# A change to a kernel

A Trainium2 kernel in Tile. Each change is traced through the code before it is run; then its result is given, and at the end why.

## The inputs

From the reference program:

~~~python
D_MODEL = 1024
BATCH = 1
SEQ = 512
DEPTH = 1
POOL_WINDOWS = (2, 4, 8, 16)
POOL_GROUPS = len(POOL_WINDOWS)
POOL_WIDTH = D_MODEL
POOL_GROUP = POOL_WIDTH // POOL_GROUPS
SGU_CHUNK = 128
SGU_WIDTH = D_MODEL
SGU_HEADS = 8
SGU_HEAD_DIM = SGU_WIDTH // SGU_HEADS
N_BRANCHES = 2
IN_WIDTH = POOL_WIDTH + 2 * SGU_WIDTH + N_BRANCHES * D_MODEL
D_FF = 2816
CONV_WIDTH = 3
PLE_DIM = 256
EPS = 1e-6
DEPTH_2 = 2
N_MIXERS = 2
A_HEADS = 16
A_KV_HEADS = 2
A_HEAD_DIM = 64
WINDOW = 128
BLOCK = 128
NUM_BUCKETS = 32
MAX_DISTANCE = 128
B_HEADS = 16
Q_LORA = 256
KV_LORA = 128
QK_NOPE = 64
QK_ROPE = 32
V_DIM = 64
ROPE_BASE = 10000.0
NEG = -1e30
N_A_LAYERS = (DEPTH_2 + 1) // 2
N_B_LAYERS = DEPTH_2 // 2
A_IN_COLS = (A_HEADS + 2 * A_KV_HEADS) * A_HEAD_DIM
B_IN_COLS = Q_LORA + KV_LORA + QK_ROPE
_drawn_inputs = setup_inputs
def setup_inputs(seed=0):
    out = dict(first_inputs(seed))
    for name, value in second_inputs(seed + 1).items():
        if name != "x":
            out[name + "_2"] = value
    return out
def setup_inputs(seed=0):
    import zlib
    import numpy as np
    out = dict(_drawn_inputs(seed))
    spreads = {}
    factors = {'sgu_norm': 8.0,
     'b_spatial': 3.188,
     'conv_b': 3.411,
     'ple_norm': 6.614,
     'a_q_gain_2': 6.822,
     'a_k_gain_2': 6.367,
     'a_sinks_2': 3.137,
     'b_q_norm_2': 8.0,
     'b_kv_norm_2': 5.158,
     'b_q_gain_2': 8.0,
     'b_k_gain_2': 7.998}
    for name, (base, spread) in spreads.items():
        noise = np.random.default_rng([zlib.crc32(name.encode()), seed]).standard_normal(out[name].shape)
        drawn = base * np.exp(spread * noise) if base else spread * noise
        out[name] = __import__('jax').numpy.asarray(drawn.astype(out[name].dtype))
    for name, factor in factors.items():
        out[name] = (out[name] * factor).astype(out[name].dtype)
    return out
~~~

## The kernel

This version passes the check below. Parts that the changes do not touch are left out, as marked.

~~~python
from contextlib import ExitStack
import fractions
import math
import numpy as np
import concourse.bass as bass
import concourse.tile as tile
from concourse import mybir
F32 = mybir.dt.float32
F32R = mybir.dt.float32r
BF16 = mybir.dt.bfloat16
I32 = mybir.dt.int32
AF = mybir.ActivationFunctionType
ALU = mybir.AluOpType
AX = mybir.AxisListType
PSUM = bass.MemoryType.PSUM
DRAM = bass.MemoryType.DRAM
P = 128
S = 512
D = 1024
KD = D // P
DFF = 2816
KF = DFF // P
EPS = 1e-6
WINDOWS = (2, 4, 8, 16)
NEG = -1e30
CH = 1024
AHEAD = 3
FW = 528
NPS = 4
WINDOW = 3413.0
LAG_A = 2
LAG_B = 2
INV_2PI = 159154943091895335768883763372514362034459645740456448747667344
TURN = []
# ... lines 35 to 38 left out
def _blocks(w, ks, c0, c1):
    return [w[k * P:(k + 1) * P, c0:c1] for k in ks]
def _cat(parts):
    return np.concatenate(parts, axis=1)
def pack_mixer(a):
    w = a["w_in"][0]
    out = []
    def proj(c0):
        out.append(_cat(_blocks(w, range(KD), c0, c0 + P)))
    def pool(g):
        wp = a["w_pool"][0][g]
        out.append(_cat([b for m in range(2) for b in _blocks(wp, range(2), m * P, (m + 1) * P)]))
    for g in range(4):
# ... lines 52 to 54 left out
        if g:
            pool(g - 1)
    pool(3)
    for j in range(KD):
        out.append(_cat(_blocks(a["w_branch_a"][0], range(KD), j * P, (j + 1) * P)))
# ... lines 60 to 74 left out
def pack_up_down(wa, wb, wd):
    out = []
    def pair(j):
        for w in (wa, wb):
            out.append(_cat(_blocks(w, range(KD), j * P, (j + 1) * P)))
    def down(half):
        bl = [b for m in range(KD) for b in _blocks(wd, range(half * 11, half * 11 + 11), m * P, (m + 1) * P)]
        for i in range(0, len(bl), 8):
            out.append(_cat(bl[i:i + 8]))
    for j in range(12):
# ... lines 85 to 90 left out
def pack_conv(a):
    w = a["w_up"][0]
    return pack_up_down(w[:, :DFF], w[:, DFF:], a["w_down"][0])
def pack_ple(a):
    out = []
    for j in range(KD):
        out.append(_cat(_blocks(a["w_ple"][0], range(2), j * P, (j + 1) * P)))
        out.append(_cat(_blocks(a["w_ple_gate"][0], range(KD), j * P, (j + 1) * P)))
    return out
def pack_ffn(which, i):
    def f(a):
        return pack_up_down(a[f"ffn{which}_wg_2"][i], a[f"ffn{which}_wu_2"][i], a[f"ffn{which}_wd_2"][i])
    return f
def pack_out(w):
    return [_cat(_blocks(w, range(4 * half, 4 * half + 4), j * P, (j + 1) * P)) for half in range(2) for j in range(KD)]
def pack_attn_a(a):
    w = a["a_w_in_2"][0]
    out = []
    for kk in range(2):
        out.append(_cat(_blocks(w, range(4 * kk, 4 * kk + 4), 1024, 1280)))
    wq = w[:, :1024].reshape(D, 2, 8, 64).transpose(0, 2, 1, 3).reshape(D, 1024)
    for c0 in range(0, 1024, 256):
        for kk in range(2):
            out.append(_cat(_blocks(wq, range(4 * kk, 4 * kk + 4), c0, c0 + 256)))
    wo = a["a_w_out_2"][0].reshape(2, 8, 64, D).transpose(1, 0, 2, 3).reshape(D, D)
    return out + pack_out(wo)
def pack_attn_b(a):
    w = a["b_w_in_2"][0]
    out = []
    for m in range(3):
        out.append(_cat(_blocks(w, range(KD), m * P, (m + 1) * P)))
    out.append(_cat(_blocks(w, range(KD), 384, 416)))
    for g in range(4):
        out.append(_cat(_blocks(a["b_w_uq_2"][0], range(2), g * 384, (g + 1) * 384)))
        out.append(_cat(_blocks(a["b_w_ukv_2"][0], range(1), g * 512, (g + 1) * 512)))
    return out + pack_out(a["b_w_out_2"][0])
def _cols(v):
    return np.ascontiguousarray(v.reshape(-1, P).T)
def _rows(v):
    return np.broadcast_to(v.reshape(1, -1), (P, v.size))
def pack_vecs(a):
# ... lines 132 to 159 left out
    off, n = {}, 0
    for k, v in parts.items():
        off[k] = n
        n += v.shape[1]
    return off, _cat(list(parts.values()))
def pack_consts():
# ... lines 166 to 170 left out
    parts = {
        "id": np.eye(P, dtype=np.float32),
        "ma": np.where((rel >= 0) & (rel < P), 0.0, NEG).astype(np.float32),
        "tri": (r[None, :] >= r[:, None]).astype(np.float32),
        "mb": np.where(r[None, :] <= r[:, None], 0.0, NEG).astype(np.float32),
        "th": np.tile(th, 4).reshape(P, 1),
# ... lines 177 to 180 left out
    off, n = {}, 0
    for k, v in parts.items():
        off[k] = n
        n += v.shape[1]
# ... lines 185 to 204 left out
class View:
    def __init__(self, base, shape, dtype, steps):
        self.base, self.shape, self.dtype, self.steps = base, shape, dtype, steps
    def _then(self, shape, name, *args, dtype=None, **kw):
        return View(self.base, list(shape), dtype or self.dtype, self.steps + [(name, args, kw)])
    def __getitem__(self, idx):
        ix = idx if isinstance(idx, tuple) else (idx,)
        shape = []
        for i, n in enumerate(self.shape):
            if i >= len(ix):
                shape.append(n)
            elif isinstance(ix[i], slice):
                shape.append(len(range(*ix[i].indices(n))))
        return self._then(shape, "__getitem__", idx)
    def bitcast(self, dt):
        return self._then(self.shape, "bitcast", dt, dtype=dt)
    def unsqueeze(self, d):
        return self._then(self.shape[:d] + [1] + self.shape[d:], "unsqueeze", d)
    def to_broadcast(self, shape):
        return self._then(shape, "to_broadcast", list(shape))
    def rearrange(self, pattern, **sizes):
        left, right = pattern.split("->")
        def terms(side):
            out, cur = [], None
            for w in side.replace("(", " ( ").replace(")", " ) ").split():
                if w == "(":
                    cur = []
                elif w == ")":
                    out.append(cur)
                    cur = None
                elif cur is None:
                    out.append([w])
                else:
                    cur.append(w)
            return out
        size = dict(sizes)
        for group, n in zip(terms(left), self.shape):
            known = math.prod(size.get(w, 1) for w in group)
            for w in group:
                size.setdefault(w, n // known)
        shape = [math.prod(size[w] for w in group) for group in terms(right)]
        return self._then(shape, "rearrange", pattern, **sizes)
    def real(self):
        r = self.base.real()
        for name, args, kw in self.steps:
            r = getattr(r, name)(*args, **kw)
        return r
class LazyTile(View):
    def __init__(self, pool, shape, dtype, name, tag, bufs):
        View.__init__(self, self, list(shape), dtype, [])
        self.pool, self.name, self.bufs = pool, name, bufs
        self.slot = (id(pool), tag)
        self.tile = None
        self.written, self.read = [], []
        self.left = 0
    def real(self):
        if self.tile is None:
            self.tile = self.pool.pool.tile(self.shape, self.dtype, name=self.name, tag=self.slot[1], bufs=self.bufs)
        return self.tile
class LazyPool:
    def __init__(self, pool, bufs, space):
        self.pool, self.bufs = pool, bufs
        self.pool_psum, self.is_dram = space == PSUM, space == DRAM
    def tile(self, shape, dtype, name, tag=None, bufs=None):
        return LazyTile(self, shape, dtype, name, tag or name, bufs or self.bufs)
class Instr:
    __slots__ = ("eng", "name", "args", "kw", "deps", "outs", "tiles", "cost", "lat", "new", "table", "n", "after",
                 "ready", "bytes", "key", "rows")
class Engine:
    def __init__(self, order, name):
        self.order, self.name = order, name
    def __getattr__(self, method):
        return lambda *a, **k: self.order.add(self.name, method, a, k)
class Order:
    LAT = 150.0
    TABLES = {AF.Gelu: "g", AF.Silu: "s", AF.Sin: "s", AF.Sigmoid: "d", AF.Exp: "e"}
    def __init__(self, nc):
        self.nc = nc
        self.ops = []
        self.bias = 0
        self.trace = None
        for e in ("tensor", "vector", "scalar", "gpsimd", "sync"):
            setattr(self, e, Engine(self, e))
    @staticmethod
    def _size(v):
        return math.prod(v.shape[1:])
    def _cost(self, o):
        kw, a = o.kw, o.args
        if o.name == "dma_start":
            return 60.0
        if o.eng == "tensor":
            if o.name == "transpose":
                return 107.0
            n = math.prod(kw["rhs"].shape[1:])
            dt = kw["rhs"].dtype
            if dt == F32R:
                return max(n / 2.4 + 0.5, 56.0)
            return 4 * (n / 2.4 + 2.5) if dt == F32 else max(n / 2.4 + 2.5, 27.0)
        out = kw["out"] if "out" in kw else a[0]
        src = kw.get("in_", kw.get("in0", out))
        n = max(self._size(out), self._size(src))
        psum = any(isinstance(v, View) and v.base.pool.pool_psum for v in list(kw.values()) + list(a))
        if o.eng == "scalar":
            extra = sum(isinstance(kw.get(k), View) for k in ("scale", "bias", "accum_out"))
            return n / 1.2 + 95 + 93 * extra
        if o.eng == "vector":
            if o.name == "memset":
                return 20.0
            if o.name == "reciprocal":
                return 6.3 * n + 70
            fast = o.name in ("tensor_copy", "tensor_scalar") and not psum
            return n / (1.92 if fast else 0.96) + 70
        if o.name == "memset":
            return 50.0
        return (3.4 if o.name == "tensor_copy" else 2.24) * n + 80
    def add(self, eng, name, args, kw):
        o = Instr()
        o.eng, o.name, o.args, o.kw = eng, name, args, kw
        o.n = len(self.ops)
        o.key = o.n + self.bias
        vals = list(args) + list(kw.values())
        outs = [kw[k] for k in ("out", "accum_out") if isinstance(kw.get(k), View)]
        if "out" not in kw and args and isinstance(args[0], View):
            outs.append(args[0])
        deps, o.new, o.tiles = set(), [], []
        bases = {}
        for v in vals:
            if isinstance(v, View):
                bases[id(v.base)] = v.base
        wr = {id(v.base) for v in outs}
        for i, b in bases.items():
            o.tiles.append(b)
            b.left += 1
            if not b.written and i in wr and not b.read:
                o.new.append(b)
            deps.update(b.written)
            if i in wr:
                deps.update(b.read)
                if b.pool.is_dram:
                    deps.difference_update(b.written)
                    b.written.append(o)
                else:
                    b.written, b.read = [o], []
            else:
                b.read.append(o)
        o.deps = deps
        o.table = self.TABLES.get(kw.get("func")) if eng == "scalar" else None
        o.cost = self._cost(o)
        o.rows = kw["rhs"].shape[0] / P if "rhs" in kw else 1.0
        o.bytes = 0
        if name == "dma_start":
            v = kw["out"] if isinstance(kw["out"], View) else kw["in_"]
            o.bytes = 4 * math.prod(v.shape)
        self.ops.append(o)
        return o
    def arrange(self):
        import heapq
        count, uses = {}, {}
        after = [[] for _ in self.ops]
        for o in self.ops:
            count[o.n] = len(o.deps)
            o.ready = 0.0
            for d in o.deps:
                after[d.n].append(o)
            for b in o.new:
                uses.setdefault(b.slot, []).append((o.key, b))
        fifo = {k: [b for _, b in sorted(v, key=lambda z: z[0])] for k, v in uses.items()}
        head = {k: 0 for k in fifo}
        free = {k: v[0].bufs for k, v in fifo.items()}
        engines = ("tensor", "vector", "scalar", "gpsimd", "sync")
        wait = {e: [] for e in engines}
        able = {e: [] for e in engines}
        clock = {e: 0.0 for e in engines}
        table, dma = None, 0.0
        warm, busy, window = False, 0.0, 0.0
        done = []
        events = []
        for o in self.ops:
            if not count[o.n]:
                heapq.heappush(wait[o.eng], (0.0, o.key, o.n))
        now, out = 0.0, []
        def fits(o):
            need = {}
            for b in o.new:
                need[b.slot] = need.get(b.slot, 0) + 1
            for k, c in need.items():
                if free[k] < c or any(b not in o.new for b in fifo[k][head[k]:head[k] + c]):
                    return False
            return True
        while len(out) < len(self.ops):
            progress = False
            while events and events[0][0] <= now:
                _, n, kind = heapq.heappop(events)
                progress = True
                for b in self.ops[n].tiles:
                    b.left -= 1
                    if not b.left:
                        free[b.slot] = free.get(b.slot, 0) + 1
            for e in engines:
                if clock[e] > now:
                    continue
                while wait[e] and wait[e][0][0] <= now:
                    _, k, n = heapq.heappop(wait[e])
                    heapq.heappush(able[e], (k, n))
                if not able[e]:
                    continue
                held, pick = [], None
                while able[e] and len(held) < 64:
                    k, n = heapq.heappop(able[e])
                    o = self.ops[n]
                    if (not o.new or fits(o)) and (e != "scalar" or o.table is None or o.table == table
                                                   or not any(self.ops[m].table is not None for _, m in held)):
                        if pick is None or (o.table == table and k < pick[0] + 150):
                            if pick is not None:
                                held.append(pick)
                            pick = (k, n)
                            if e != "scalar" or o.table is None or o.table == table:
                                break
                            continue
                    held.append((k, n))
                for h in held:
                    heapq.heappush(able[e], h)
                if pick is None:
                    continue
                o = self.ops[pick[1]]
                for b in o.new:
                    free[b.slot] -= 1
                    head[b.slot] += 1
                c = o.cost
                if e == "tensor":
                    while now >= window + WINDOW:
                        warm = busy > 0.6 * WINDOW
                        busy, window = 0.0, window + WINDOW
                    if not warm:
                        c *= 2
                    busy += c * o.rows
                if o.table is not None and o.table != table:
                    table = o.table
                    c += 1283.0
                clock[e] = now + c
                if self.trace is not None:
                    self.trace[o.n] = (now, now + c)
                end = now + c
                if o.bytes:
                    dma = max(dma, end + 600.0) + o.bytes / 368.0
                    end = dma + 1500.0
                out.append(o)
                heapq.heappush(events, (end, o.n, 0))
                for x in after[o.n]:
                    x.ready = max(x.ready, end + (0.0 if x.eng == o.eng == "tensor" else self.LAT))
                    count[x.n] -= 1
                    if not count[x.n]:
                        heapq.heappush(wait[x.eng], (x.ready, x.key, x.n))
                progress = True
            if len(out) == len(self.ops):
                break
            nxt = [t for t in [events[0][0] if events else None] + [clock[e] for e in engines]
                   + [wait[e][0][0] for e in engines if wait[e]] if t is not None and t > now]
            if not nxt:
                if progress:
                    continue
                stuck = [(e, self.ops[n].name, n, [b.name for b in self.ops[n].new]) for e in engines
                         for _, n in sorted(able[e])[:2]]
                raise RuntimeError(f"no order found: {stuck}")
# ... lines 469 to 471 left out
    def emit(self):
        def real(v):
            return v.real() if isinstance(v, View) else v
        for o in self.arrange():
            getattr(getattr(self.nc, o.eng), o.name)(*[real(a) for a in o.args],
                                                     **{k: real(v) for k, v in o.kw.items()})
class Weights:
    def __init__(self, nc, pool, flat, sizes):
        self.nc, self.pool, self.flat, self.sizes = nc, pool, flat, sizes
        self.off = 0
        self.made = 0
        self.used = 0
        self.ready = {}
    def _make(self):
        nc, i = self.nc, self.made
        n = self.sizes[i]
        raw = self.pool.tile([P, CH], F32, name="wr", tag="wr", bufs=3)[:, :n]
        h = self.pool.tile([P, CH], F32R, name="wh", tag="wh", bufs=AHEAD + 1)[:, :n]
        lo = self.pool.tile([P, CH], F32R, name="wl", tag="wl", bufs=AHEAD + 1)[:, :n]
        src = self.flat[self.off:self.off + P * n].rearrange("(p n) -> p n", p=P)
        first = i == 0
        step = n // 4 if first else n
        for o in range(0, n, step):
            c = slice(o, o + step)
            nc.sync.dma_start(out=raw[:, c], in_=src[:, c])
            nc.scalar.copy(out=h[:, c], in_=raw[:, c])
            (nc.vector if first else nc.gpsimd).tensor_tensor(out=lo[:, c], in0=raw[:, c], in1=h[:, c].bitcast(F32),
                                                              op=ALU.subtract)
        self.ready[i] = (h, lo)
        self.off += P * n
        self.made += 1
    def next(self, n):
        while self.made < len(self.sizes) and self.made <= self.used + AHEAD:
            self._make()
        assert self.sizes[self.used] == n, (self.used, self.sizes[self.used], n)
        r = self.ready.pop(self.used)
        self.used += 1
        return r
class Core:
    def __init__(self, ctx, tc, A, sizes, vo, co):
        self.tc, self.A = tc, A
        self.nc = nc = Order(tc.nc)
        def pool(name, bufs, space=None):
            kw = {} if space is None else {"space": space}
            return LazyPool(ctx.enter_context(tc.tile_pool(name=name, bufs=bufs, **kw)), bufs, space)
        self.cp = pool("c", 1)
        self.xp = pool("x", 1)
        self.wp = pool("w", 1)
        self.opp = pool("op", 22)
        self.fp = pool("f", 1)
        self.smp = pool("sm", 2)
        self.pp = pool("ps", 8, PSUM)
        self.dp = pool("dr", 1, DRAM)
        self.vo, self.co = vo, co
        self.vec = self.cp.tile([P, A["vec"].shape[1]], F32, name="vec")
        self.con = self.cp.tile([P, A["con"].shape[1]], F32, name="con")
        self.ones = self.cp.tile([P, P], F32, name="ones")
        self.mcol = self.cp.tile([P, 1], F32, name="mcol")
        self.x = [self.xp.tile([P, S], F32, name=f"x{j}") for j in range(KD)]
        self.W = Weights(nc, self.wp, A["w"], sizes)
        self.bg = []
    def start(self, x_in):
        nc, A = self.nc, self.A
        nc.sync.dma_start(out=self.vec, in_=A["vec"])
        for j in range(KD):
            nc.sync.dma_start(out=self.x[j], in_=x_in[j * P:(j + 1) * P, :])
            if j == 0:
                self.W._make()
        nc.sync.dma_start(out=self.con, in_=A["con"])
        nc.vector.memset(self.ones, 1.0)
        nc.vector.memset(self.mcol, 1.0 / D)
    def c(self, name, n, o=0):
        i = self.co[name] + o
        return self.con[:, i:i + n]
    def v(self, name, j=0, n=1):
        i = self.vo[name] + j
        return self.vec[:, i:i + n]
    def f(self, n=S):
        return self.fp.tile([P, FW], F32, name="f", tag="f", bufs=12)[:, :n]
    def e(self, n=S, dt=F32):
        return self.fp.tile([P, FW], dt, name="e", tag="e", bufs=6)[:, :n]
    def op(self):
        t = self.opp.tile([P, 2, S], F32R, name="op", tag="op")
        return t[:, 0], t[:, 1]
    def opf(self):
        return self.opp.tile([P, 2 * S], F32, name="opf", tag="op")
    def ps(self):
        return self.pp.tile([P, S], F32, name="ps", tag="ps", bufs=NPS)
    def pt(self):
        return self.pp.tile([P, S], F32, name="pt", tag="pt", bufs=8 - NPS)
    def sm(self, tag, shape, dt=F32, bufs=None):
        return self.smp.tile([P] + shape, dt, name=tag, tag=tag, bufs=bufs)
    def scratch(self):
        t, at = self.opf(), [0]
        def take(n, dt=F32):
            r = t[:, at[0]:at[0] + n]
            at[0] += n
            return r if dt == F32 else r.bitcast(dt)
        return take
    def step(self, n=1):
        for _ in range(n):
            if self.bg:
                self.bg.pop(0)()
    def mm(self, ps, w, x, start, stop):
        te = self.nc.tensor
        te.matmul(ps, lhsT=w[0], rhs=x[0], start=start, stop=False)
        te.matmul(ps, lhsT=w[0], rhs=x[1], start=False, stop=False)
        te.matmul(ps, lhsT=w[1], rhs=x[0], start=False, stop=stop)
    def proj(self, ops, w, o=0, ps=None):
        ps = ps if ps is not None else self.ps()
        for k in range(len(ops)):
            self.mm(ps, self.wsl(w, o + k * P, P), ops[k], k == 0, k == len(ops) - 1)
        return ps
    def wsl(self, w, o, n):
        return w[0][:, o:o + n], w[1][:, o:o + n]
    def split(self, src, dst=None, scale=None):
        nc = self.nc
        h, lo = dst if dst is not None else self.op()
        if scale is None:
            nc.scalar.copy(out=h, in_=src)
            nc.vector.tensor_tensor(out=lo, in0=src, in1=h.bitcast(F32), op=ALU.subtract)
        else:
            nc.scalar.activation(out=h, in_=src, func=AF.Copy, scale=scale)
            nc.vector.scalar_tensor_tensor(out=lo, in0=src, scalar=scale, in1=h.bitcast(F32),
                                           op0=ALU.mult, op1=ALU.subtract)
        return h, lo
# ... lines 598 to 610 left out
    def sumsq(self, srcs):
        nc = self.nc
        acc = None
        for s in srcs:
            q = self.f()
            nc.scalar.activation(out=q, in_=s, func=AF.Square)
            if acc is None:
                acc = q
            else:
                nc.vector.tensor_tensor(out=acc, in0=acc, in1=q, op=ALU.add)
        return acc
    def mean_tok(self, acc, n):
        nc = self.nc
        ps = self.pt()
        for t in range(4):
            nc.tensor.matmul(ps[:, t:t + 1], lhsT=acc[:, t * P:(t + 1) * P], rhs=self.mcol, start=True, stop=True)
        v = self.sm("msv", [4])
        nc.vector.tensor_scalar(out=v, in0=ps[:, 0:4], scalar1=float(D) / n, scalar2=EPS, op0=ALU.mult, op1=ALU.add)
        return v
    def rstd_tok(self, tag="rtok"):
        return self.rsqrt(self.mean_tok(self.sumsq(self.x), D), 4, tag)
    def bcast(self, y):
        nc = self.nc
        dg = self.f()
        for t in range(4):
            nc.vector.tensor_scalar(out=dg[:, t * P:(t + 1) * P], in0=self.c("id", P), scalar1=y[:, t:t + 1],
                                    scalar2=None, op0=ALU.mult)
        ps = self.pt()
        nc.tensor.matmul(ps, lhsT=self.ones, rhs=dg, start=True, stop=True)
        o = self.f()
        nc.scalar.copy(out=o, in_=ps)
        return o
    def operands(self, gain):
        return [self.split(self.x[j], scale=gain[:, j:j + 1]) for j in range(KD)]
    def mul(self, out, a, b):
        self.nc.vector.tensor_tensor(out=out, in0=a, in1=b, op=ALU.mult)
        return out
    def mixer(self):
        nc, W = self.nc, self.W
        xo = self.operands(self.v("mix", 0, KD))
        rt = self.rstd_tok()
        rB = self.bcast(rt)
        ws, bs = [], []
        tri = self.c("tri", P)
        for i in range(2):
            ws.append(self.e())
            bs.append(self.e())
            nc.gpsimd.dma_start(out=ws[i], in_=self.A["wsT"][:, i * S:(i + 1) * S])
            nc.gpsimd.dma_start(out=bs[i], in_=self.A["bsp"][:, i * S:(i + 1) * S])
            w4 = ws[i].rearrange("p (h t) -> p h t", h=4)
            nc.gpsimd.tensor_tensor(out=w4, in0=w4, in1=tri.unsqueeze(1).to_broadcast([P, 4, P]), op=ALU.mult)
        def window(g, j):
            w = WINDOWS[g]
            ps = self.proj(xo, W.next(CH))
            z = self.f(FW)
            nc.vector.memset(z[:, 0:16], 0.0)
            self.mul(z[:, 16:], ps, rB)
            cur, sh = z, 1
            while sh < w:
                nx = self.f(FW)
                nc.vector.memset(nx[:, 0:16], 0.0)
                nc.gpsimd.tensor_tensor(out=nx[:, 16:], in0=cur[:, 16:], in1=cur[:, 16 - sh:FW - sh], op=ALU.add)
                cur, sh = nx, 2 * sh
            self.mul(cur[:, 16:16 + w - 1], cur[:, 16:16 + w - 1], self.c(f"rc{w}", w - 1))
            o = self.f()
            nc.vector.scalar_tensor_tensor(out=o, in0=cur[:, 16:], scalar=1.0 / w, in1=z[:, 16:],
                                           op0=ALU.mult, op1=ALU.subtract)
            return self.split(o)
        pooled, ya = {}, {}
        def pool(g):
            w = W.next(4 * P)
            for m in range(2):
                ps = self.proj(pooled[g], w, m * 2 * P)
                ya[2 * g + m] = self.split(ps, scale=self.v("psc", 2 * g + m))
        def gate():
            ps = self.proj(xo, W.next(CH))
            s = self.mul(self.f(), ps, rB)
            nc.scalar.activation(out=s, in_=s, func=AF.Sigmoid)
            return s
        tt = []
        for g in range(4):
            pooled[g] = []
            for j in range(2):
                pooled[g].append(window(g, j))
                tt.append(gate())
            if g:
                pool(g - 1)
        pool(3)
        ya = [ya[j] for j in range(KD)]
        for j in range(KD):
# ... lines 701 to 724 left out
        def mix(h, u):
            ps = self.ps()
            d0 = (h % 4) * P
            for n in range(4):
                nc.tensor.matmul(ps[:, n * P:(n + 1) * P], lhsT=vo[n][:, h * P:(h + 1) * P],
                                 rhs=wso[:, n, (h % 2) * P:(h % 2 + 1) * P], start=True, stop=True)
            o = self.f()
            nc.vector.scalar_tensor_tensor(
# ... lines 733 to 738 left out
        for h in range(8):
            ps = self.proj(xo, W.next(CH))
            u = self.mul(self.f(), ps, rB)
            nc.scalar.activation(out=u, in_=u, func=AF.Gelu)
            if prev is not None:
                mix(*prev)
            if h % 2 == 0:
# ... lines 746 to 763 left out
    def out_proj(self, ops):
        for m in range(KD):
            ps = self.proj(ops, self.W.next(CH))
            self.nc.vector.tensor_tensor(out=self.x[m], in0=ps, in1=self.x[m], op=ALU.add)
    def half_proj(self, ops, m):
        ps = self.proj(ops, self.W.next(4 * P))
        self.nc.vector.tensor_tensor(out=self.x[m], in0=ps, in1=self.x[m], op=ALU.add)
    def up_down(self, pair, scale):
        nc, W = self.nc, self.W
        hid = {}
        def down(half):
            n, w, left = 0, None, 88
            for m in range(KD):
                ps = self.ps()
                for k in range(11):
                    if n % 8 == 0:
                        w = W.next(min(8, left) * P)
                        left -= 8
                    self.mm(ps, self.wsl(w, (n % 8) * P, P), hid[half * 11 + k], k == 0, k == 10)
                    n += 1
                if scale == 1.0:
                    nc.vector.tensor_tensor(out=self.x[m], in0=ps, in1=self.x[m], op=ALU.add)
                else:
                    nc.vector.scalar_tensor_tensor(out=self.x[m], in0=ps, scalar=scale, in1=self.x[m],
                                                   op0=ALU.mult, op1=ALU.add)
# ... lines 789 to 800 left out
        def conv(i):
            ps = self.proj(xo, W.next(CH))
            u = self.f(2 + S)
            nc.vector.memset(u[:, 0:2], 0.0)
            self.mul(u[:, 2:], ps, rB)
            c = self.f()
            nc.scalar.activation(out=c, in_=u[:, 2:], func=AF.Identity, scale=self.v("cw2", i), bias=self.v("cb", i))
            nc.vector.scalar_tensor_tensor(out=c, in0=u[:, 1:1 + S], scalar=self.v("cw1", i), in1=c,
                                           op0=ALU.mult, op1=ALU.add)
            nc.vector.scalar_tensor_tensor(out=c, in0=u[:, 0:S], scalar=self.v("cw0", i), in1=c,
                                           op0=ALU.mult, op1=ALU.add)
            return c
        def pair(j):
            a = conv(j)
            nc.scalar.activation(out=a, in_=a, func=AF.Gelu)
            b = conv(KF + j)
            self.mul(a, a, b)
            return self.split(a)
        self.up_down(pair, 1.0)
    def ple(self):
        nc, W = self.nc, self.W
        po = []
        for k in range(2):
            t = self.f()
            nc.gpsimd.dma_start(out=t, in_=self.A["pT"][k * P:(k + 1) * P, :])
            po.append(self.split(t))
        xo = self.operands(self.v("ple", 0, KD))
# ... lines 828 to 837 left out
    def final_and_ffn(self):
        nc = self.nc
        gg = self.sm("gg", [KD])
        self.mul(gg, self.v("fin", 0, KD), self.v("f10", 0, KD))
        xo = self.operands(gg)
        r1 = self.bcast(self.rstd_tok())
        for j in range(KD):
            nc.vector.scalar_tensor_tensor(out=self.x[j], in0=self.x[j], scalar=self.v("fin", j), in1=r1,
                                           op0=ALU.mult, op1=ALU.mult)
        rB = self.bcast(self.rstd_tok())
        self.mul(rB, rB, r1)
        self.swiglu(xo, rB)
    def ffn(self, name):
        xo = self.operands(self.v(name, 0, KD))
        rB = self.bcast(self.rstd_tok())
        self.swiglu(xo, rB)
    def swiglu(self, xo, rB):
        nc, W = self.nc, self.W
        def pair(j):
            ps = self.proj(xo, W.next(CH))
            g = self.mul(self.f(), ps, rB)
            nc.scalar.activation(out=g, in_=g, func=AF.Silu)
            ps = self.proj(xo, W.next(CH))
            u = self.mul(self.f(), ps, rB)
            self.mul(g, g, u)
            return self.split(g)
        self.up_down(pair, 0.5)
    def plan_bias(self):
        nc, A = self.nc, self.A
        self.bias = self.dp.tile([16, P, 4, 2 * P], F32, name="bias")
        st = {}
        def setup():
            np_ = S + P
            pos = self.opf().bitcast(I32)[:, :np_]
            nc.gpsimd.dma_start(out=pos, in_=A["pos"][:, :np_])
            sc = self.scratch()
            rbd, d = sc(P), sc(64)
            nc.gpsimd.dma_start(out=rbd, in_=A["rbd"])
            tmp = sc(np_, I32)
            nc.vector.tensor_scalar(out=tmp, in0=pos[:, :np_], scalar1=12, scalar2=None, op0=ALU.arith_shift_right)
            self.hi = self.cp.tile([P, np_], F32, name="poshi")
            self.lo = self.cp.tile([P, np_], F32, name="poslo")
# ... lines 880 to 886 left out
            for i in range(3):
                b = self.cp.tile([P, 64], BF16, name=f"rbp{i}")
# ... lines 889 to 892 left out
        def chunk(n, sh, c):
            if c % 2 == 0:
                st["s"] = [self.e().rearrange("p (h s) -> p h s", h=8) for _ in range(2)]
            i0 = 32 * (n - 1 + sh) + 8 * c
            sh3 = [P, 4, P]
            qa, qb = n * P, (n + 1) * P
            g = self.fp.tile([P, 8, P], BF16, name="g", tag="e", bufs=6)
# ... lines 900 to 912 left out
            pv = ps.rearrange("p (s h) -> p h s", h=16)
            m = self.c("ma", 32, sh * P + 32 * c).unsqueeze(1).to_broadcast([P, 8, 32])
            o = 32 * (c % 2)
            for hb in range(2):
                nc.vector.tensor_tensor(out=st["s"][hb][:, :, o:o + 32], in0=pv[:, 8 * hb:8 * hb + 8],
                                        in1=m, op=ALU.add)
            if c % 2:
                s0 = sh * P + 32 * (c - 1)
                st["out"] = [(self.bias[8 * hb:8 * hb + 8, :, n, s0:s0 + 64].rearrange("h q s -> q h s"), st["s"][hb])
                             for hb in range(2)]
        def flush():
            for dst, src in st.pop("out", []):
                nc.sync.dma_start(out=dst, in_=src)
        def step(*at):
            flush()
            chunk(*at)
        self.bg.append(setup)
        for n in range(4):
            for sh in range(2):
                if n or sh:
                    for c in range(4):
                        self.bg.append(lambda n=n, sh=sh, c=c: step(n, sh, c))
        self.bg.append(flush)
    def transpose(self, ps, src):
        self.nc.tensor.transpose(out=ps, in_=src, identity=self.c("id", P))
    def attn_a(self):
        nc, W = self.nc, self.W
# ... lines 940 to 943 left out
        def tok(pss):
            w = [W.next(CH) for _ in range(2)]
            for t in range(4):
                for k in range(KD):
                    self.mm(pss[t], (xo[k][0][:, t * P:(t + 1) * P], xo[k][1][:, t * P:(t + 1) * P]),
                            self.wsl(w[k // 4], (k % 4) * 256, 256), k == 0, k == KD - 1)
        def norms(fs, tag):
            nh = fs[0].shape[1] // 64
            ss = self.sm("ass" + tag, [2, nh])
            for i, f in enumerate(fs):
                q = self.f(nh * 64)
                nc.gpsimd.tensor_tensor(out=q, in0=f, in1=f, op=ALU.mult)
                nc.vector.tensor_reduce(out=ss[:, i], in_=q.rearrange("p (h d) -> p h d", h=nh), axis=AX.X, op=ALU.add)
            sv = ss.rearrange("p a b -> p (a b)")
            nc.vector.tensor_scalar(out=sv, in0=sv, scalar1=1.0 / 64, scalar2=EPS, op0=ALU.mult, op1=ALU.add)
            y = self.rsqrt(sv, 2 * nh, "ay" + tag)
            for i, f in enumerate(fs):
                f = f.rearrange("p (h d) -> p h d", h=nh)
                self.mul(f, f, y[:, i * nh:(i + 1) * nh].unsqueeze(2).to_broadcast([P, nh, 64]))
        def turned(srcs):
            ps = self.pt()
            for t in range(4):
                self.transpose(ps[:, t * P:(t + 1) * P], srcs[t])
            return ps
        def project():
            banks = [self.ps() for _ in range(2)]
            pss = [banks[t // 2][:, (t % 2) * 256:(t % 2) * 256 + 256] for t in range(4)]
            tok(pss)
            return pss
# ... lines 973 to 980 left out
        kb = [self.opp.tile([P, 2, S], F32R, name="op", tag="op") for _ in range(2)]
# ... lines 982 to 988 left out
        def quarter():
            pss = project()
            f = [self.f() for _ in range(2)]
            for t in range(4):
                nc.scalar.activation(out=f[t // 2][:, (t % 2) * 256:(t % 2 + 1) * 256], in_=pss[t], func=AF.Copy,
                                     scale=rt[:, t:t + 1])
            norms(f, "q")
            fs.append(f)
        def queries(j):
            o = (j % 2) * P
            return self.split(turned([fs[j // 2][t // 2][:, (t % 2) * 256 + o:(t % 2) * 256 + o + P] for t in range(4)]),
                              scale=gq)
# ... lines 1001 to 1082 left out
    def plan_rope(self):
        nc = self.nc
        N = 64
        def setup():
# ... lines 1087 to 1103 left out
            def frac(dst, src):
                nc.vector.tensor_copy(out=ki, in_=src)
                nc.vector.tensor_tensor(out=dst, in0=src, in1=ki, op=ALU.subtract)
# ... lines 1107 to 1111 left out
            def centre(dst, src, shift):
                nc.vector.tensor_scalar(out=dst, in0=src, scalar1=shift, scalar2=None, op0=ALU.add)
                nc.vector.tensor_scalar(out=pr, in0=dst, scalar1=12582912.0, scalar2=None, op0=ALU.add)
                nc.vector.tensor_scalar(out=pr, in0=pr, scalar1=12582912.0, scalar2=None, op0=ALU.subtract)
                nc.vector.tensor_tensor(out=dst, in0=dst, in1=pr, op=ALU.subtract)
                nc.vector.tensor_scalar(out=dst, in0=dst, scalar1=0.49999997, scalar2=-0.49999997,
                                        op0=ALU.min, op1=ALU.max)
# ... lines 1119 to 1126 left out
            for nm in ("bqr", "bkr"):
                tc_ = self.cp.tile([P, 4, 32], F32, name="tc" + nm)
                ts_ = self.cp.tile([P, 4, 32], F32, name="ts" + nm)
# ... lines 1130 to 1137 left out
    def attn_b(self):
# ... lines 1139 to 1141 left out
        mbb = self.cp.tile([P, P], BF16, name="mbb")
        idb = self.cp.tile([P, P], BF16, name="idb")
        nc.vector.tensor_copy(out=mbb, in_=self.c("mb", P))
        nc.vector.tensor_copy(out=idb, in_=self.c("id", P))
# ... lines 1146 to 1247 left out
        def turned(srcs):
            ps = self.pt()
            for t in range(4):
                self.transpose(ps[:96, t * P:(t + 1) * P], srcs[t])
            return ps[:96]
        dst = [(0, 0), (1, 0), (2, 0), (1, 3 * P)]
        def heads(st, hd):
            qT, kT = self.f()[:96], self.f()[:96]
            nc.scalar.activation(out=qT, in_=turned([q[:, hd] for q in st["q"]]), func=AF.Copy,
                                 scale=self.v("bq")[:96])
            nc.vector.tensor_scalar(out=kT, in0=turned([k[:, hd] for k in st["k"]]), scalar1=self.v("bk")[:96],
                                    scalar2=None, op0=ALU.mult)
            return qT, kT
# ... lines 1261 to 1334 left out
    def emit(self):
        with self.tc.manual_schedule():
            self.nc.emit()
    def finish(self, y):
        for j in range(KD):
            self.nc.sync.dma_start(out=y[j * P:(j + 1) * P, :], in_=self.x[j])
PHASES = [
# ... lines 1342 to 1365 left out
def body(tc, A, phases, sizes, vo, co):
    with ExitStack() as ctx:
        core = Core(ctx, tc, A, sizes, vo, co)
        core.start(A["xT"])
        core.plan_bias()
        core.plan_rope()
        for _, f in phases:
            f(core)
        core.finish(A["yT"])
        core.emit()
def kernel(**inputs):
# ... lines 1377 to 1381 left out
    A = {}
    for name, arr in arrays.items():
        A[name] = nc.dram_tensor(f"in_{name}", arr.shape, mybir.dt.from_np(arr.dtype), kind="ExternalInput").ap()
    A["yT"] = nc.dram_tensor("out_y", (D, S), F32, kind="ExternalOutput").ap()
# ... lines 1386 to 1391 left out
~~~

## The check

Each version is built for the chip and then run in the instruction-level simulator with its race detector on. The run must end, and the outputs must be finite and agree with the reference within bounds. A version can fail by a data race, a semaphore race, a deadlock, NaN or inf, wrong values, a read of memory that it has not written, or a refusal by the build. The simulator fills memory that was never written with NaN and refuses most reads of bytes that still belong to an earlier tile. Tile gives a tile its slot at its first write; tiles of one tag take their slots in the order in which the code first writes them, while other ready work may be reordered; a deadlock over slots is found when the kernel is built.

## Change 1, to the kernel above

~~~diff
--- before.py
+++ after.py
@@ -244,6 +244,22 @@
                 size.setdefault(w, n // known)
         shape = [math.prod(size[w] for w in group) for group in terms(right)]
         return self._then(shape, "rearrange", pattern, **sizes)
+    def box(self):
+        whole = [(0, n) for n in self.base.shape]
+        if self.base.pool.pool_psum or not self.steps or self.steps[0][0] != "__getitem__":
+            return whole
+        ix = self.steps[0][1][0]
+        ix = ix if isinstance(ix, tuple) else (ix,)
+        out = []
+        for i, n in enumerate(self.base.shape):
+            if i >= len(ix):
+                out.append((0, n))
+            elif isinstance(ix[i], slice):
+                r = range(*ix[i].indices(n))
+                out.append((r.start, r.stop))
+            else:
+                out.append((ix[i], ix[i] + 1))
+        return out
     def real(self):
         r = self.base.real()
         for name, args, kw in self.steps:
@@ -255,7 +271,7 @@
         self.pool, self.name, self.bufs = pool, name, bufs
         self.slot = (id(pool), tag)
         self.tile = None
-        self.written, self.read = [], []
+        self.uses = []
         self.left = 0
     def real(self):
         if self.tile is None:
@@ -327,26 +343,24 @@
         if "out" not in kw and args and isinstance(args[0], View):
             outs.append(args[0])
         deps, o.new, o.tiles = set(), [], []
-        bases = {}
         for v in vals:
-            if isinstance(v, View):
-                bases[id(v.base)] = v.base
-        wr = {id(v.base) for v in outs}
-        for i, b in bases.items():
-            o.tiles.append(b)
-            b.left += 1
-            if not b.written and i in wr and not b.read:
-                o.new.append(b)
-            deps.update(b.written)
-            if i in wr:
-                deps.update(b.read)
-                if b.pool.is_dram:
-                    deps.difference_update(b.written)
-                    b.written.append(o)
-                else:
-                    b.written, b.read = [o], []
-            else:
-                b.read.append(o)
+            if isinstance(v, View) and v.base not in o.tiles:
+                o.tiles.append(v.base)
+                v.base.left += 1
+                if not v.base.uses:
+                    o.new.append(v.base)
+        for write, vs in ((False, [v for v in vals if isinstance(v, View) and not any(v is w for w in outs)]),
+                          (True, outs)):
+            for v in vs:
+                box, kept = v.box(), []
+                for use in v.base.uses:
+                    p, pbox, pwrite = use
+                    meet = all(a < d and c < b for (a, b), (c, d) in zip(box, pbox))
+                    if p is not o and meet and (write or pwrite):
+                        deps.add(p)
+                    if not (write and p is not o and all(a <= c and d <= b for (a, b), (c, d) in zip(box, pbox))):
+                        kept.append(use)
+                v.base.uses = kept + [(o, box, write)]
         o.deps = deps
         o.table = self.TABLES.get(kw.get("func")) if eng == "scalar" else None
         o.cost = self._cost(o)
@@ -383,8 +397,11 @@
             if not count[o.n]:
                 heapq.heappush(wait[o.eng], (0.0, o.key, o.n))
         now, out = 0.0, []
+        placed = set()
         def fits(o):
             need = {}
+            if any(id(b) not in placed and b not in o.new for b in o.tiles):
+                return False
             for b in o.new:
                 need[b.slot] = need.get(b.slot, 0) + 1
             for k, c in need.items():
@@ -412,7 +429,7 @@
                 while able[e] and len(held) < 64:
                     k, n = heapq.heappop(able[e])
                     o = self.ops[n]
-                    if (not o.new or fits(o)) and (e != "scalar" or o.table is None or o.table == table
+                    if fits(o) and (e != "scalar" or o.table is None or o.table == table
                                                    or not any(self.ops[m].table is not None for _, m in held)):
                         if pick is None or (o.table == table and k < pick[0] + 150):
                             if pick is not None:
@@ -428,6 +445,7 @@
                     continue
                 o = self.ops[pick[1]]
                 for b in o.new:
+                    placed.add(id(b))
                     free[b.slot] -= 1
                     head[b.slot] += 1
                 c = o.cost
@@ -669,7 +687,8 @@
             while sh < w:
                 nx = self.f(FW)
                 nc.vector.memset(nx[:, 0:16], 0.0)
-                nc.gpsimd.tensor_tensor(out=nx[:, 16:], in0=cur[:, 16:], in1=cur[:, 16 - sh:FW - sh], op=ALU.add)
+                eng = nc.gpsimd if sh in (1, 4) else nc.vector
+                eng.tensor_tensor(out=nx[:, 16:], in0=cur[:, 16:], in1=cur[:, 16 - sh:FW - sh], op=ALU.add)
                 cur, sh = nx, 2 * sh
             self.mul(cur[:, 16:16 + w - 1], cur[:, 16:16 + w - 1], self.c(f"rc{w}", w - 1))
             o = self.f()
~~~

### Trace

1. The diff, in order.
- `View.box()` is new. It gives one (start, stop) pair per dimension of the base tile, from the first step only. PSUM tiles, and views whose first step is not `__getitem__`, get the whole tile.
- `LazyTile` swaps `written`/`read` for `uses`, a list of (instruction, box, is-write).
- `Order.add` draws dependencies between overlapping boxes and marks a tile new at its first use.
- `arrange` gains `placed`; `fits` refuses an instruction whose tiles have no slot yet, and is now asked of every instruction.
- In `window`, the adds with sh 2 and 8 move from GpSimd to VectorE. Tag "f" (12 slots, 528 columns) is touched; no bufs or shape changes.

2. Question: can a box be smaller than the bytes touched? For `h = t[:, 0]` on base [P, 2, S], the box is (0,128),(0,1),(0,512), and `lo` gets (1,2) in the middle. For `z = self.f(FW)` the first step is `[:, :528]`, so `z[:, 0:16]` and `z[:, 16:]` both carry (0,128),(0,528). Later steps only narrow, rearrange, bitcast, unsqueeze or broadcast what the first selected. In `self.opf().bitcast(I32)[:, :np_]` the first step is bitcast, so the box is whole. `scratch` slices first and bitcasts after, so its box stays in base columns. An integer n gives (n, n+1), and slices go through `indices`. A negative integer would be wrong, but no printed first step uses one. A box errs only on the large side.

3. Question: does dropping old uses lose an edge? A write removes a use only where `write and p is not o` and its own box contains the old one. Containment of non-empty boxes makes `meet` true, and `write` is true, so `deps.add(p)` ran for that same use. A later access meeting the removed box meets the new write's box too, and waits for it. The chain stays intact with over-large boxes as well.

4. Question: what of in-place operands? `self.mul(a, a, b)` passes one object as `out` and `in0`; the read list excludes it by `v is w`, and the write pass takes edges to every overlapping reader and writer. With two view objects, as in `self.mul(cur[:, 16:16 + w - 1], cur[:, 16:16 + w - 1], ...)`, the read is recorded first. The write pass then skips its own entry because of `p is not o`. `memset` and `matmul` have no `out`, so `args[0]` goes into `outs`; `accum_out` is collected too. Closed by the two-pass loop.

5. PSUM. The matmuls of a `proj` call hold one whole-tile box, so 24 of them chain: each meets its predecessor's write and drops it. In `project` two 256-column groups share a bank. `tok` adds all of t=0 before t=1, and whole boxes keep that order. The Trainium skill's PSUM page says a `first_mm` clears the bank's bits over its quadrants, so interleaving two open groups would break sums; here t=1's start follows t=0's stop, so nothing interleaves. `transpose` and `mean_tok` writes to column parts stay ordered likewise.

6. What is freed by the finer boxes? A matmul on `w[0]`, `x[0]` no longer waits for `lo`, as `t[:, 0]` and `t[:, 1]` do not meet. The next, with `rhs=x[1]`, meets `lo`'s write and waits. In `norms`, `ss[:, 0]` and `ss[:, 1]` become independent writes, while `sv = ss.rearrange(...)` starts with rearrange and so waits for both.

7. Question: can a second partial writer be emitted before the tile has a slot? With ss, the i=0 reduce is the first use and is in `o.new`; the i=1 reduce has `o.new` without ss. `id(b) not in placed and b not in o.new` holds it until i=0 is picked, when `placed.add(id(b))` runs. So the first emitted instruction of a tile is still its first added one, and that is a write in the printed code. The tile objects are held by `o.tiles`, so ids are not reused.

8. Slot release. `left` is raised once per tile per instruction (`v.base not in o.tiles`) and lowered on the completion event. A slot is free only after every user has been emitted, so a new tile of the tag is emitted after all accesses of the old one. Early, middle and late tiles of "f" obey the same count. The `placed` set never grants a slot; `free` and `head` still do.

9. Question: can the greedy order get stuck? Take the pending instruction of smallest key where keys follow program order: its dependencies, placers and the earlier tiles of its tags have been emitted. Live tiles in its tag come earlier in the FIFO, and those with no later use have been freed. So it fits whenever plain program order fits, and removing edges does not alter this. It is popped first, so the cap of 64 held entries cannot hide it, and the scalar table test sees an empty `held`. Keys shifted by `self.bias` could depart from program order, but `Order` sets it to 0. A held instruction becomes legal when its placer is picked; `clock[e]` then lies ahead, so `nxt` is not empty.

10. DRAM bias. Formerly bias writes skipped earlier writes. Now boxes such as (8hb, 8hb+8), (0,128), (n, n+1), (s0, s0+64) do not meet for different hb, n or s0, so they stay free of each other. A later read whose box meets them waits. The first flush places the tile. The attention lines that read bias are left out, but any first index gives a box at least as large as its access.

11. The moved add. `eng = nc.gpsimd if sh in (1, 4) else nc.vector`: for w=16, sh runs 1, 2, 4, 8, giving GpSimd, Vector, GpSimd, Vector; for w=2 only GpSimd. At sh=8 the reads are columns 16..528 and 8..520, both 512 wide; columns 8..16 come from `memset(nx[:, 0:16], 0.0)` of the previous round, on which the box of 528 forces an edge. Operands are F32 in SBUF from partition 0, so the VectorE warning about inputs in different quadrants does not apply. Output `nx` is another tile, so nothing overlaps. The neighbouring VectorE memset of `nx` and the following `self.mul` read or write the same box and are ordered; engine changes are tracked by the framework's semaphores. The skill's shared port with GpSimd costs time only. The result is the same fp32 add.

12. Leftovers: a use of `written` or `read` in a left-out line would fail at the build; every printed one is replaced. No pool grows, so no space sum is needed.

13. Weighing: no step ended in a fault. The riskiest new access is an early partial write or read of a tile whose other half is unwritten, closed by `if any(id(b) not in placed and b not in o.new for b in o.tiles)` with the overlap edges. Residual doubt lies in the unprinted index forms. The forecast is that it passes.

Verdict before the run: it passes the check (chance of passing: 87 in 100).

### Result

The version passed the check.

## Why change 1 passed

A near version deadlocked:

~~~text
DeadlockException: Deadlock detected!
Tile wr_4298 (needed by I-4299, InstDMACopy from kernel.py::490) is waiting for a slot of tag 'wr' (without tag= or offset=, a tile's tag is its name) of pool 'w' (bufs=3); all of that tag's slots are held by wr_4133, wr_4183, wr_4247.
Tile op_4265 (needed by I-4266, InstTensorCopy from kernel.py::490) is waiting for a slot of tag 'op' (without tag= or offset=, a tile's tag is its name) of pool 'op' (bufs=22); all of that tag's slots are held by op_118, op_2528, op_2565, op_2603, op_2641, op_2679, op_2717, op_2755, op_2793, op_2927, op_3059, op_3185, op_3306, op_3434, op_3551, op_3672, op_3789, op_3910, op_4027, op_4148, op_96, opf_484.
[cut]
~~~

From that version to this one:

~~~diff
--- before.py
+++ after.py
@@ -398,6 +398,9 @@
                 heapq.heappush(wait[o.eng], (0.0, o.key, o.n))
         now, out = 0.0, []
+        placed = set()
         def fits(o):
             need = {}
+            if any(id(b) not in placed and b not in o.new for b in o.tiles):
+                return False
             for b in o.new:
                 need[b.slot] = need.get(b.slot, 0) + 1
@@ -427,5 +430,5 @@
                     k, n = heapq.heappop(able[e])
                     o = self.ops[n]
-                    if (not o.new or fits(o)) and (e != "scalar" or o.table is None or o.table == table
+                    if fits(o) and (e != "scalar" or o.table is None or o.table == table
                                                    or not any(self.ops[m].table is not None for _, m in held)):
                         if pick is None or (o.table == table and k < pick[0] + 150):
@@ -443,4 +446,5 @@
                 o = self.ops[pick[1]]
                 for b in o.new:
+                    placed.add(id(b))
                     free[b.slot] -= 1
                     head[b.slot] += 1
~~~

The easiest place to break is slot accounting. `arrange` counts a slot when it picks the instruction whose `o.new` holds the tile, but `real()` makes the tile at whichever instruction is emitted first. Whole-tile dependencies used to make these the same: a second writer of an SBUF or PSUM tile waited on `b.written`. Boxes remove that edge when two parts do not meet.

`if any(id(b) not in placed and b not in o.new for b in o.tiles)` restores the agreement without restoring the edge, with `placed.add(id(b))` at the pick and `fits(o)` asked of every instruction. The near version's `(not o.new or fits(o))` let an instruction without new tiles skip the test. It could take a real slot while `free` and `head` stood unchanged, so the emitted order could need more slots than the tag has.

The message agrees: op_4265 waits while 22 tiles hold all 22 slots of tag `op`, and wr_4298 waits behind three. A pair of that kind is in `setup`: `rbd` is filled by a GpSimd DMA and `tmp` by a VectorE instruction, in disjoint columns of one tile. The message does not name the pair. The rule comes from the code and the message: the slot goes to the first write emitted, so the counted instruction must be that one.

On a chip. No chip run of this version is shown, and a pass in the simulator leaves that open.

The trace in hindsight. The forecast was right. Step 7 decided it: it asked whether a partial writer can be emitted before the tile has its slot and closed it with the line the near version lacks. Its example was `ss`; the message shows tags `op` and `wr`.

Step 5 says "so 24 of them chain" of a `proj` call: that holds for eight operands only; `pool` passes two, giving 6, and `half_proj` takes four k-blocks, giving 12. The ordering it draws is unaffected. Step 10 says "The first flush places the tile": the first two `flush()` calls find no `st["out"]` and send nothing, so the tile is placed by the first DMA of the first `flush()` that has an entry.

Step 10 rested partly on unseen readers of the bias, step 12 on unseen uses of `written`. For this build and check, the pass settles that no order was stuck and no old attribute was missed.

To carry over. When whole-tile dependencies are refined to sub-tile boxes in a reordering scheduler that counts slots, check that the instruction charged for a tile's slot is still the first one emitted that touches the tile.
